# A change to a kernel

A Trainium2 kernel in Tile. Each change is traced through the code before it is run; then its result is given, and at the end why.

## The inputs

From the reference program:

~~~python
D_MODEL = 1024
BATCH = 1
SEQ = 1024
DEPTH = 1
DEC_BATCH = 8
DEC_SEQ = 8
PAST_LEN = 8192
PAGE_SIZE = 128
HEAD_DIM = 64
N_RET_HEADS = 8
RET_WIDTH = N_RET_HEADS * HEAD_DIM
N_SWA_HEADS = 8
N_SWA_KV = 2
SWA_GROUP = N_SWA_HEADS // N_SWA_KV
SWA_WIDTH = N_SWA_HEADS * HEAD_DIM
SWA_KV_WIDTH = N_SWA_KV * HEAD_DIM
MIX_WIDTH = RET_WIDTH + SWA_WIDTH
IN_WIDTH = 4 * RET_WIDTH + SWA_WIDTH + 2 * SWA_KV_WIDTH
D_FF = 4 * D_MODEL
WINDOW = 128
RET_CHUNK = 128
EPS = 1e-6
NEG_INF = -1e30
kernel_name = "hymba_retention_swa_sink_decode_step"
_drawn_inputs = setup_inputs
def setup_inputs(seed: int = 0) -> dict:
    key = jax.random.key(seed)
    ks = jax.random.split(key, 14)
    wb = min(WINDOW, PAST_LEN)
    f32 = jnp.float32
    return {
        "x_prompt": jax.random.normal(ks[0], (BATCH, SEQ, D_MODEL), f32),
        "x_sample": jax.random.normal(ks[1], (DEC_BATCH, DEC_SEQ, D_MODEL), f32),
        "state_ret": 0.5 * jax.random.normal(ks[2], (DEC_BATCH, N_RET_HEADS, HEAD_DIM, HEAD_DIM), f32),
        "cache_swa_k": jax.random.normal(ks[3], (DEC_BATCH, wb, N_SWA_KV, HEAD_DIM), f32),
        "cache_swa_v": jax.random.normal(ks[4], (DEC_BATCH, wb, N_SWA_KV, HEAD_DIM), f32),
        "norm_mix_gain": 1.0 + 0.02 * jax.random.normal(ks[5], (D_MODEL,), f32),
        "w_in": jax.random.normal(ks[6], (D_MODEL, IN_WIDTH), f32) * D_MODEL ** -0.5,
        "q_norm_gain": 1.0 + 0.02 * jax.random.normal(ks[7], (HEAD_DIM,), f32),
        "k_norm_gain": 1.0 + 0.02 * jax.random.normal(ks[8], (HEAD_DIM,), f32),
        "attn_sinks": jax.random.normal(ks[9], (N_SWA_HEADS,), f32),
        "w_out": jax.random.normal(ks[10], (MIX_WIDTH, D_MODEL), f32) * MIX_WIDTH ** -0.5,
        "norm_ffn_gain": 1.0 + 0.02 * jax.random.normal(ks[11], (D_MODEL,), f32),
        "w_up": jax.random.normal(ks[12], (D_MODEL, D_FF), f32) * D_MODEL ** -0.5,
        "w_down": jax.random.normal(ks[13], (D_FF, D_MODEL), f32) * D_FF ** -0.5,
    }
def setup_inputs(seed=0):
    import zlib
    import numpy as np
    out = dict(_drawn_inputs(seed))
    spreads = {}
    factors = {'q_norm_gain': 8.0, 'k_norm_gain': 2.961, 'norm_ffn_gain': 3.255, 'attn_sinks': 8.0}
    for name, (base, spread) in spreads.items():
        noise = np.random.default_rng([zlib.crc32(name.encode()), seed]).standard_normal(out[name].shape)
        drawn = base * np.exp(spread * noise) if base else spread * noise
        out[name] = __import__('jax').numpy.asarray(drawn.astype(out[name].dtype))
    for name, factor in factors.items():
        out[name] = (out[name] * factor).astype(out[name].dtype)
    return out
~~~

## The kernel

This version passes the check below. Parts that the changes do not touch are left out, as marked.

~~~python
from contextlib import ExitStack
import numpy as np
import concourse.bass as bass
import concourse.tile as tile
from concourse import mybir
from concourse._compat import with_exitstack
F32 = mybir.dt.float32
F32R = mybir.dt.float32r
AF = mybir.ActivationFunctionType
ALU = mybir.AluOpType
AX = mybir.AxisListType
PSUM = bass.MemoryType.PSUM
DRAM = bass.MemoryType.DRAM
TC_KW = {"schedule_with_timeline_sim": True}
P = 128
WARM = 18
T = 1088
NB = 8
Q = 272
CH = ((0, 384), (384, 384), (768, 320))
EPS = 1e-6
def tok_tile(t):
    off = 960 if t == 8 else t * 128
    c = min(off // 384, 2)
    return off, c, off - CH[c][0]
@with_exitstack
def hymba_layer(ctx: ExitStack, tc: tile.TileContext, a: dict, o: dict):
    nc = tc.nc
# ... lines 29 to 40 stand in the diff
        return t_
    def wload(src, kk, name, lo_eng="p", parts=2, after=()):
        hi = ring.tile([P, 2048], F32R, tag="whi", name=name + "_hi")
        lo = ring.tile([P, 2048], F32R, tag="wlo", name=name + "_lo")
        n = 2048 // parts
        after = list(after)
        for h in range(2):
            raw = ring.tile([P, 1024], F32, tag="raw", name=f"{name}_raw{h}", bufs=3)
            for q in range(0, 1024, n):
                nc.sync.dma_start(raw[:, q : q + n], src[:, h * 1024 + q : h * 1024 + q + n])
                if after:
                    load_x(*after.pop(0))
            for q in range(0, 1024, n):
                h_, l_ = (v[:, h * 1024 + q : h * 1024 + q + n] for v in (hi, lo))
                r_ = raw[:, q : q + n]
                nc.scalar.copy(h_, r_)
                eng = nc.vector if lo_eng[(2 * h + q // n) % len(lo_eng)] == "v" else nc.gpsimd
                eng.tensor_tensor(l_, r_, h_.bitcast(F32), ALU.subtract)
        return hi.rearrange("p (k n) -> p k n", k=kk), lo.rearrange("p (k n) -> p k n", k=kk)
# ... lines 60 to 64 left out
    xs = [slot3(6 + c, F32, f"x{c}", cw) for c, (c0, cw) in enumerate(CH)]
    def load_x(c, k, n):
        c0, cw = CH[c]
        nc.sync.dma_start(
            xs[c][:, k : k + n, :],
            a["xT"][:, 8 * c0 + k * cw : 8 * c0 + (k + n) * cw].rearrange("p (k n) -> p k n", k=n),
# ... lines 71 to 77 left out
    g_ffn = cload("g_ffn")
# ... lines 79 to 81 left out
    mhalf = const.tile([P, 1], F32, name="mhalf")
    nc.vector.memset(mhalf, -0.5)
    nsinks = const.tile([P, 9], F32, name="nsinks")
    nc.vector.tensor_scalar_mul(nsinks, sinks, -1.0)
    qg8 = const.tile([P, 1], F32, name="qg8")
    nc.vector.tensor_scalar_mul(qg8, qkg[:, 0:1], 0.125)
    halves2 = const.tile([P, 2], F32, name="halves2")
# ... lines 89 to 95 stand in the diff
    g_d = scratch.tile([P, 4, T], F32, name="g_d")
    ms_hi_d = scratch.tile([P, 4, T], F32, name="ms_hi_d")
    ms_lo_d = scratch.tile([P, 4, T], F32, name="ms_lo_d")
    mr_hi_d = scratch.tile([P, 4, T], F32, name="mr_hi_d")
    mr_lo_d = scratch.tile([P, 4, T], F32, name="mr_lo_d")
    y_d = scratch.tile([P, 4, 4, 2, Q], F32, name="y_d")
    u_d = [scratch.tile([P, 2, 2, 7, Q], F32, name=f"u_d{g}") for g in range(8)]
    def rsqrt_inplace(ap, n):
        nc.gpsimd.tensor_tensor(ap, ap, mhalf.broadcast_to([P, n]), ALU.pow)
    def split_scaled(src, gain, hi, lo):
        nc.scalar.activation(hi, src, AF.Copy, scale=gain)
        nc.vector.scalar_tensor_tensor(lo, src, gain, hi.bitcast(F32), ALU.mult, ALU.subtract)
    def square_sum(acc, src, k, nm, pool=False):
        cw = src.shape[-1]
        if pool:
            sq = acc if k == 0 else sp.tile([P, 384], F32, tag="qkst", name=f"sq{nm}_{k}")[:, :cw]
            nc.gpsimd.tensor_tensor(sq, src, src, ALU.mult)
            if k:
                nc.gpsimd.tensor_tensor(acc, acc, sq, ALU.add)
            return
        if k == 0:
            nc.scalar.activation(acc, src, AF.Square)
        else:
            sq = nt.tile([P, 512], F32, tag="ntmp", name=f"sq{nm}_{k}")
            nc.scalar.activation(sq[:, :cw], src, AF.Square)
            nc.vector.tensor_tensor(acc, acc, sq[:, :cw], ALU.add)
    def col_sums(out, src, rhs):
        for q in range(0, 128, 32):
            nc.tensor.matmul(out[q : q + 32], src[:, q : q + 32], rhs, start=True, stop=True)
    def inv_rms(acc, offs, rst, nm):
        n = len(offs)
        ps = psB.tile([P, 512], F32, tag="t2", name="psr" + nm)
        for i, r in enumerate(offs):
            col_sums(ps[:, i : i + 1], acc[:, r : r + 128], ones[:, 0:1])
        nc.vector.tensor_scalar(rst, ps[:, :n], 1.0 / 1024.0, EPS, ALU.mult, ALU.add)
        rsqrt_inplace(rst, n)
    def spread(c, rst, rsb):
        c0, cw = CH[c]
        n = min(cw, 1024 - c0) // 128
        nc.sync.dma_start(r_d[c0 : c0 + n * 128].rearrange("(t p) -> p t", p=128), rst[:, :n])
        if c == 2:
            nc.sync.dma_start(r_d[1024:1088].rearrange("(p t) -> p t", t=1), rst[64:128, n : n + 1])
        nc.sync.dma_start(rsb, r_d[c0 : c0 + cw].unsqueeze(0).broadcast_to([P, cw]))
    OFFS = ((0, 128, 256), (0, 128, 256), (0, 128, 192))
    def mm3(ps, lh, ll, rh, rl, first, last, more=False):
        nc.tensor.matmul(ps, lh, rh, start=first, stop=False, skip_group_check=more)
        nc.tensor.matmul(ps, ll, rh, start=False, stop=False, skip_group_check=more)
        nc.tensor.matmul(ps, lh, rl, start=False, stop=last, skip_group_check=more)
    psA = front.enter_context(tc.tile_pool(name="psA", bufs=3, space=PSUM))
    psB = front.enter_context(tc.tile_pool(name="psB", bufs=2, space=PSUM))
    wps = psB.tile([P, 512], F32, tag="t3", name="wps", bufs=1)
    for _ in range(WARM):
        nc.tensor.matmul(wps[:64, :64], ones, ones, start=True, stop=True)
    banks = ((psA, "mm", 3), (psB, "t1", 2), (psA, "mm", 3), (psB, "t2", 2), (psA, "mm", 3), (psB, "t1", 2), (psB, "t2", 2), (psB, "t3", 1))
    turn = [0]
    def bank(name):
        pool, tag, n = banks[turn[0] % 8]
        turn[0] += 1
        return pool.tile([P, 512], F32, tag=tag, bufs=n, name=name)
    hn = []
# ... lines 156 to 163 stand in the diff
    def proj_tok(t, w, ps):
        _, c, r = tok_tile(t)
        hi, lo = hn[c]
        for k in range(8):
# ... lines 168 to 177 stand in the diff
            lh, ll = (w[i][:, k, j * 128 : j * 128 + 128] for i in range(2))
            mm3(ps[:, :cw], lh, ll, hn[c][0][:, k, :], hn[c][1][:, k, :], k == 0, k == 7)
        return ps
    for c, (c0, cw) in list(enumerate(CH))[:2]:
        for k in range(8):
            square_sum(rsb[:, c0 : c0 + cw], xs[c][:, k, :], k, f"m{c}", c < 2)
    qs01 = slot(6, F32, "qs01").rearrange("p (j n) -> p j n", j=4)
    sl7, sl8 = slot(7, F32, "q2v"), None
# ... lines 186 to 188 left out
    q8 = sp.tile([P, 8, 4, 8], F32, tag="q8", name="q8", bufs=1)
    nc.vector.memset(q8s, 0.0)
    slopes = sp.tile([P, 8], F32, tag="slopes", name="slopes", bufs=1)
    for h in range(8):
        nc.gpsimd.memset(slopes[:, h : h + 1], -(2.0 ** -(h + 1)))
    dtab = sp.tile([P, 256], F32, tag="dtab", name="dtab", bufs=1)
    nslope = sp.tile([P, 1], F32, tag="nslope", name="nslope", bufs=1)
    for d_, s_ in ((dtab, "dtab"), (nslope, "nslope")):
        nc.sync.dma_start(d_, a[s_])
    k8 = sp.tile([P, 192], F32, tag="k8", name="k8", bufs=1)
    v8 = sp.tile([64, 128], F32, tag="v8", name="v8", bufs=1)
    rq = sp.tile([P, 8, 2, 4], F32, tag="rq", name="rq", bufs=1)
    nsl = sp.tile([P, 8, 2, 4], F32, tag="nsl", name="nsl", bufs=1)
    def inv_rms_q(c):
        t_ = slice(3 * c, min(3 * c + 3, 8))
        n = t_.stop - t_.start
        rt8 = rst[:, t_].unsqueeze(2).broadcast_to([P, n, 8])
        rqf, nslf = (v[:, t_].rearrange("p t h j -> p t (h j)") for v in (rq, nsl))
        nc.vector.tensor_tensor(rqf, rqf, rt8, ALU.mult)
        nc.vector.tensor_tensor(rqf, rqf, rt8, ALU.mult)
        nc.vector.tensor_scalar(rqf, rqf, 1.0 / 64.0, EPS, ALU.mult, ALU.add)
        rsqrt_inplace(rq[:, t_].rearrange("p t h j -> p (t h j)"), 8 * n)
        nc.vector.tensor_tensor(rqf, rqf, rt8, ALU.mult)
        nc.vector.reciprocal(nslf, rqf)
        nc.vector.tensor_tensor(nslf, nslf, slopes.unsqueeze(1).broadcast_to([P, n, 8]), ALU.mult)
    def proj_q(blk, w):
        for c, (c0, cw) in enumerate(CH):
            for jj in range(2):
                j = 2 * blk + jj
                ps = proj_feat(w, jj, c, bank("psq"))
                sq = nt.tile([P, 512], F32, tag="ntmp", name="sqq")
                nc.scalar.activation(sq[:, :cw], ps[:, :cw], AF.Square)
                n = min(cw, 1024 - c0)
                dst = qs01[:, j, c0 : c0 + cw] if c < 2 else qs2[:, j, :]
# ... lines 223 to 247 left out
    kl = sl8[:, 2048:3072]
    for c, (c0, cw) in enumerate(CH):
        acc = rsb[:, c0 : c0 + cw]
        inv_rms(acc, OFFS[c], rst[:, 3 * c : 3 * c + 3], f"m{c}")
    for c, (c0, cw) in enumerate(CH):
        spread(c, rst[:, 3 * c : 3 * c + 3], rsb[:, c0 : c0 + cw])
    w = wload(a["w_in"][2], 8, "wkv", "v")
    for t in range(9):
        off, c, r0 = tok_tile(t)
        rt = rst[:, t : t + 1]
        ps = proj_tok(t, w, psA.tile([P, 512], F32, tag="mm", name="pst"))
# ... lines 259 to 312 left out
    def softmax(s, n, sk, nsk, nm, scale=None):
# ... lines 314 to 321 left out
        for g in range(4):
            nc.scalar.activation(
                s[:, g, :], s[:, g, :], AF.Exp, bias=mx[:, g : g + 1],
                scale=1.0 if scale is None else scale[:, g : g + 1], accum_out=ss[:, g : g + 1],
# ... lines 326 to 336 left out
        for d_, m_ in ((ms_hi_d, mh), (ms_lo_d, ml)):
            nc.sync.dma_start(d_[:, :, t0 : t0 + n], m_[:, : 4 * n].bitcast(F32).rearrange("p (g n) -> p g n", g=4))
    def swa_block(c):
        pts = []
        mh = sp.tile([P, 512], F32R, tag="mh", name=f"mh{c}")
        ml = sp.tile([P, 512], F32R, tag="ml", name=f"ml{c}")
        k0 = max(c - 1, 0) * 128
        n = 128 if c == 0 else 256
        for kv in range(2):
            nm = f"p{c}_{kv}"
# ... lines 347 to 349 left out
            q_ = qs01[p_, :, c * 128 : c * 128 + 128] if c < 6 else qs2[p_, :, c * 128 - 768 : c * 128 - 640]
# ... lines 351 to 355 left out
                ps = psB.tile([P, 512], F32, tag="t1", name="sc" + nm)
# ... lines 357 to 389 left out
    for d_, s_ in ((kc, "kc"), (stab, "stab"), (vc, "vc")):
# ... lines 391 to 393 left out
    s8 = sp.tile([P, 4, 256], F32, tag="s", name="s8")[:, :, :192]
    for tt in range(2):
        ps = psB.tile([P, 512], F32, tag="t1", name="sc8")
        for t4 in (2 * tt, 2 * tt + 1):
# ... lines 398 to 409 left out
            nc.vector.scalar_tensor_tensor(
                s8[:, t4, :], stab[:, t4, :], nsl8[:, t4 : t4 + 1], ps[:, (t4 % 2) * 192 : (t4 % 2) * 192 + 192],
                ALU.mult, ALU.add,
            )
    softmax(s8, 192, sinks[:, 8:9].broadcast_to([P, 4]), nsinks[:, 8:9].broadcast_to([P, 4]), "s", rq8[:, 0:4])
    ptv = []
    for h, n in ((0, 128), (1, 64)):
        pp = transposed(s8, h * 128, n, "s")
        pt = nt.tile([P, 512], F32, tag="ntmp", name=f"pt8{h}")
        nc.vector.tensor_copy(pt[:n], pp[:n])
        ptv.append(pt.rearrange("p (t b k r) -> p t b k r", t=4, b=2, k=2))
    po8 = psB.tile([P, 512], F32, tag="t3", bufs=1, name="po8")
    rows = [slice(kv * 64, kv * 64 + 64) for kv in range(2)]
    for kv, p_ in enumerate(rows):
        nc.tensor.matmul(po8[p_, :256], v8[:, p_], ptv[1][0:64, :, :, kv, :], start=True, stop=False)
    for b in range(8):
        for kv, p_ in enumerate(rows):
# ... lines 427 to 429 left out
    mh = sp.tile([P, 512], F32R, tag="mh", name="mhs")
    ml = sp.tile([P, 512], F32R, tag="ml", name="mls")
    mhv, mlv = (v[:, :256].rearrange("p (g b i) -> p b g i", g=4, b=8) for v in (mh, ml))
    p8v = po8[:, :256].rearrange("p (b g i) -> p b g i", b=8, g=4)
    nc.scalar.copy(mhv, p8v)
    nc.vector.tensor_tensor(mlv, p8v, mhv.bitcast(F32), ALU.subtract)
    mix_store(mh, ml, 1024, 64)
    for blk in range(4):
        w = wload(a["w_in"][3 + blk], 8, f"wqk{blk}")
        dst = qr_d if blk < 2 else kr_d
        for j in range(2):
            m = (blk % 2) * 2 + j
            for c, (c0, cw) in enumerate(CH):
                ps = proj_feat(w, j, c, psA.tile([P, 512], F32, tag="mm", name="psf"))
                st = sp.tile([P, 384], F32, tag="qkst", name="qkst")
                nc.vector.tensor_tensor(st[:, :cw], ps[:, :cw], rsb[:, c0 : c0 + cw], ALU.mult)
                nc.sync.dma_start(dst[:, m, c0 : c0 + cw], st[:, :cw])
    for blk in range(2):
        w = wload(a["w_in"][7 + blk], 8, f"wg{blk}")
        for j in range(2):
            for c, (c0, cw) in enumerate(CH):
                ps = proj_feat(w, j, c, psA.tile([P, 512], F32, tag="mm", name="psg"))
                st = sp.tile([P, 384], F32, tag="qkst", name="gst")[:, :cw]
# ... lines 453 to 467 stand in the diff
    w_v = [wload(a["w_in"][9 + i], 8, f"wv{i}") for i in range(2)]
    decs = rp.tile([P, 48], F32, tag="decs", name="decs", bufs=1)
    nc.sync.dma_start(decs, a["decs"])
    kdec, kdec8, sdec, sdec8, bmask = (
        decs[:, 0:8], decs[:, 8:16], decs[:, 16:20], decs[:, 20:24], decs[:, 24:32])
    sl8b = slot(8, F32, "s0v")
    s0 = sl8b[:, :2048].rearrange("p (q b e) -> p q b e", q=4, b=8)
    nc.sync.dma_start(s0, a["s0"])
    mixtok8 = rp.tile([P, 512], F32, tag="mixtok8", name="mixtok8", bufs=1)
    state = None
    states = [rp.tile([P, 4, 2, 64], F32, tag=f"state{i}", name=f"state{i}", bufs=1) for i in range(2)]
    for st_ in states:
        nc.gpsimd.memset(st_, 0.0)
    intra = rp.tile([P, 8, 128], F32, tag="intra", name="intra", bufs=1)
    qdec = rp.tile([P, 4, 128], F32, tag="qdec", name="qdec", bufs=1)
    nc.sync.dma_start(intra, a["intraP"])
    nc.sync.dma_start(qdec, a["qdecP"])
    sl7b = slot(7, F32, "tabS")
    intraS = sl7b[:, :1024].rearrange("p (h n) -> p h n", h=8)
    qdecS = sl7b[:, 1024:1280].rearrange("p (q n) -> p q n", q=4)
    qdm = sl7b[:, 1280:1792].rearrange("p (q b h n) -> p q b h n", q=4, b=4, h=2)
    oc = sl7b[:, 1792:2304].rearrange("p (h n) -> p h n", h=8)
    ident2 = sl7b[:, 2304:2368]
    nc.sync.dma_start(intraS, a["intraS"])
# ... lines 492 to 505 stand in the diff
            for hh in range(2):
                ps = psB.tile([P, 512], F32, tag="t1", name="rs" + nm)
                p0 = hh * 64
                for p_ in range(4):
                    nc.tensor.matmul(
                        ps[64:128, p_ * 64 : p_ * 64 + 64], kt[p0 : p0 + 64, p_, 64:128], qt[p0 : p0 + 64, p_, 64:128],
                        start=True, stop=True,
                    )
                pt = rp.tile([P, 4, 128], F32, tag="rpt", name="rpt" + nm, bufs=3)
# ... lines 515 to 520 left out
        else:
            nc.scalar.copy(kh, kt)
            nc.gpsimd.tensor_tensor(kl, kt, kh.bitcast(F32), ALU.subtract)
            for hh in range(2):
                q_ = slice(hh * 64, hh * 64 + 64)
                nc.scalar.copy(qbh[q_, :, hh, :], qt[q_])
                nc.vector.tensor_tensor(qbl[q_, :, hh, :], qt[q_], qbh[q_, :, hh, :].bitcast(F32), ALU.subtract)
            for i in range(2):
                ps = psB.tile([P, 512], F32, tag="t1", name="rs" + nm)
                for p_ in (2 * i, 2 * i + 1):
                    cc = (p_ % 2) * 256
                    mm3(ps[:, cc : cc + 256], kh[:, p_, :], kl[:, p_, :], qbh[:, p_, :, :], qbl[:, p_, :, :], True, True)
                pt = rp.tile([P, 4, 128], F32, tag="rpt", name="rpt" + nm, bufs=3)
# ... lines 534 to 537 left out
        pk = psB.tile([P, 512], F32, tag="t2", name="pk" + nm)
        for p_ in range(4):
            nc.tensor.transpose(pk[:, p_ * 128 : p_ * 128 + 128], kt[:, p_, :], ident)
        kd = rp.tile([P, 512], F32, tag="kd", name="kd" + nm, bufs=1)
        nc.vector.tensor_tensor(
            kd.rearrange("p (h d) -> p h d", h=8), pk.rearrange("p (h d) -> p h d", h=8),
            (kdec8 if t == 8 else kdec).unsqueeze(2).broadcast_to([P, 8, 64]), ALU.mult,
# ... lines 545 to 548 left out
        po = psB.tile([P, 512], F32, tag="t3", bufs=1, name="ro" + nm)
        for h in range(8):
            for q_ in (slice(64, 128),) if t == 8 else (slice(0, 64), slice(64, 128)):
                nc.tensor.matmul(
                    po[q_, h * 64 : h * 64 + 64], pts[h][rr, q_], vt[rr, h * 64 : h * 64 + 64],
                    start=h == 0, stop=h == 7 and t == 0,
                )
        if t == 8:
            for hh in range(2):
                r_ = slice(hh * 64, hh * 64 + 64)
                nc.gpsimd.tensor_tensor(
                    qdm[r_, :, :, hh, :], qt[r_, :, 64:128].rearrange("p q (b n) -> p q b n", b=4),
                    qdecS[r_].rearrange("p q (b n) -> p q b n", b=4), ALU.mult,
                )
            pc = psB.tile([P, 512], F32, tag="t2", name="pc" + nm)
# ... lines 564 to 578 left out
            for p_ in range(4):
                pu = psB.tile([P, 512], F32, tag="t2", name="pu" + nm)
                for hh in range(2):
                    h = 2 * p_ + hh
                    vx = sl8b[:, 2048 + hh * 512 : 2560 + hh * 512]
                    nc.gpsimd.tensor_tensor(
                        vx[64:128].rearrange("p (b e) -> p b e", b=8),
                        vt[64:128, h * 64 : h * 64 + 64].unsqueeze(1).broadcast_to([64, 8, 64]),
                        bmask[64:128].unsqueeze(2).broadcast_to([64, 8, 64]), ALU.mult,
# ... lines 588 to 593 left out
                nc.vector.scalar_tensor_tensor(sv, sv, sdec8[:, p_ : p_ + 1], pu, ALU.mult, ALU.add)
            nc.sync.dma_start(o["s0"], s0)
        else:
            if cross:
                qd = rp.tile([P, 4, 128], F32, tag="qd", name="qd" + nm, bufs=1)
                nc.gpsimd.tensor_tensor(qd, qt, qdec, ALU.mult)
# ... lines 600 to 604 left out
            pu = psB.tile([P, 512], F32, tag="t2", name="pu" + nm)
            for h in range(8):
                q_ = slice((h % 2) * 64, (h % 2) * 64 + 64)
                nc.tensor.matmul(
                    pu[q_, (h // 2) * 64 : (h // 2) * 64 + 64], kd[:, h * 64 : h * 64 + 64], vt[:, h * 64 : h * 64 + 64],
# ... lines 610 to 612 left out
            new = states[t % 2]
            for hh in range(2):
                q_ = slice(hh * 64, hh * 64 + 64)
                if t == 0:
                    nc.vector.tensor_copy(new[q_, :, hh, :], puv[q_])
                else:
                    for p_ in range(4):
                        nc.vector.scalar_tensor_tensor(
                            new[q_, p_, hh, :], state[q_, p_, hh, :], sdec[q_, p_ : p_ + 1], puv[q_, p_, :],
                            ALU.mult, ALU.add,
                        )
            state = new
            if t == NB - 1:
                for hh in range(2):
                    nc.sync.dma_start(o["st"][hh * 64 : hh * 64 + 64], state[hh * 64 : hh * 64 + 64, :, hh, :])
        sq = rp.tile([P, 512], F32, tag="osq", name="osq" + nm, bufs=1)
        nc.scalar.activation(sq[rr], po[rr], AF.Square)
        r = rp.tile([P, 8], F32, tag="orr", name="orr" + nm)
# ... lines 631 to 637 stand in the diff
        )
        return mt, gt
    def mix_block(t, mt, gt):
        off, c, r0 = tok_tile(t)
        d0 = 64 if t == 8 else 0
        pm = psB.tile([P, 512], F32, tag="t2", name="pm")
        for p_ in range(4):
            nc.tensor.transpose(
                pm[:, p_ * 128 + d0 : p_ * 128 + 128], mt[d0:, p_ * 128 : p_ * 128 + 128], ident[d0:, d0:]
            )
        src = pm.rearrange("p (k n) -> p k n", k=4)[:, :, d0:]
        hi, lo = (mixb[:, t % 3, i, :, d0:] for i in range(2))
        g_ = gt[:, :, d0:]
        nc.vector.tensor_tensor(g_, src, g_, ALU.mult)
        nc.scalar.copy(hi, g_)
        nc.gpsimd.tensor_tensor(lo, g_, hi.bitcast(F32), ALU.subtract)
# ... lines 654 to 751 stand in the diff
        nc.vector.tensor_scalar(rf, ps[:, :5], 1.0 / 1024.0, EPS, ALU.mult, ALU.add)
        rsqrt_inplace(rf, 5)
        c0 = 2 * Q * s
        nc.sync.dma_start(r_d[c0 : c0 + 512].rearrange("(t p) -> p t", p=128), rf[:, :4])
        nc.sync.dma_start(r_d[c0 + 512 : c0 + 544].rearrange("(p t) -> p t", t=1), rf[96:128, 4:5])
# ... lines 757 to 799 stand in the diff
            t_ = held[n, s]
            nc.vector.tensor_tensor(t_, t_, bank_, ALU.add)
            return t_
        def act(t_, src, s, h, dst):
            nc.vector.scalar_tensor_tensor(t_, src, 0.0, rsf[:, s, h, :], ALU.max, ALU.mult)
            nc.scalar.activation(dst, t_, AF.Square)
        for i in PROD:
            w = next(gen)
            for s in range(2):
                bk, first = home[i][0][s], home[i][1]
                for k in range(4):
                    lh, ll = (w[:, j, k * 128 : k * 128 + 128] for j in range(2))
                    rh, rl = (ops[RIGHT[i]][s][j][:, k, :] for j in range(2))
                    mm3(bk, lh, ll, rh, rl, first and k == 0, k == 3, not first)
                if i in (1, 6, 7):
                    t_ = held[i, s] = tq(f"m{i}", s)
# ... lines 816 to 823 stand in the diff
                    act(tq("v", s), bk, s, 0, rt[s][:, B21, :])
                    held["v", s] = None
                if i == 3:
                    t_ = add(6, s, bk)
                    r12 = mid.tile([P, Q], F32, tag="r12", name=f"r12{fp}_{s}", bufs=2)
                    act(t_, t_, s, 1, r12)
                    r = rt[s]
                    sub = lambda o_, p_, q_: nc.gpsimd.tensor_tensor(o_, p_, q_, ALU.subtract)
                    sub(r[:, T1, :], r12, r[:, B11, :])
                    sub(r[:, T2, :], r[:, B22, :], r[:, T1, :])
                    sub(r[:, T3, :], r[:, B22, :], r12)
                    sub(r[:, T4, :], r[:, B21, :], r[:, T2, :])
                    nc.sync.dma_start(u_d[fp // 2][:, fp % 2, s, :, :], r)
# ... lines 837 to 898 stand in the diff
    i = np.arange(128, dtype=f)
    diff = i[None, :] - i[:, None]
    intra = np.where(diff >= 0, np.exp(lg[:, None, None] * np.maximum(diff, 0)), 0).astype(f) * f(0.125)
    intraP = np.ascontiguousarray(intra.transpose(1, 0, 2))
    intraS = np.zeros((128, 8, 128), f)
    for b in range(8):
# ... lines 905 to 941 left out
_OUTS = {
    "yT": (128, 4, 4, 2, Q), "kp": (128, 128), "vp": (128, 128), "kc": (128, 8, 128), "vc": (120, 8, 128),
    "vc_new": (64, 128), "s0": (128, 4, 8, 64), "st": (128, 4, 64),
}
def _layout(inp):
# ... lines 947 to 949 left out
    ar["xT"] = np.concatenate(
        [xa[c0 : c0 + cw].reshape(cw, 8, 128).transpose(2, 1, 0).reshape(128, 8 * cw) for c0, cw in CH], axis=1
    )
    ar["xY"] = xa.reshape(2, 544, 8, 128).transpose(3, 0, 2, 1)
# ... lines 954 to 998 left out
~~~

## The check

Each version is built for the chip and then run in the instruction-level simulator with its race detector on. The run must end, and the outputs must be finite and agree with the reference within bounds. A version can fail by a data race, a semaphore race, a deadlock, NaN or inf, wrong values, a read of memory that it has not written, or a refusal by the build. The simulator fills memory that was never written with NaN and refuses most reads of bytes that still belong to an earlier tile. Tile gives a tile its slot at its first write; tiles of one tag take their slots in the order in which the code first writes them, while other ready work may be reordered; a deadlock over slots is found when the kernel is built.

## Change 1, to the kernel above

~~~diff
--- before.py
+++ after.py
@@ -29,12 +29,17 @@
     const = ctx.enter_context(tc.tile_pool(name="const", bufs=1))
     front = ExitStack()
     slots = front.enter_context(tc.tile_pool(name="slots", bufs=1))
-    ring = front.enter_context(tc.tile_pool(name="ring", bufs=2))
+    proj = ExitStack()
+    hnp = proj.enter_context(tc.tile_pool(name="hn", bufs=1, side="right", reuse_waits="tile"))
+    ring = proj.enter_context(tc.tile_pool(name="ring", bufs=2, side="right", reuse_waits="tile"))
     scratch = ctx.enter_context(tc.tile_pool(name="scratch", bufs=1, space=DRAM))
     def slot(i, dt, name):
         return slots.tile([P, 3072], dt, tag=f"s{i}", name=name)
     def slot3(i, dt, name, cw):
         return slot(i, dt, name)[:, : 8 * cw].rearrange("p (k n) -> p k n", k=8)
+    def hn_tile(x, c, cw):
+        t_ = hnp.tile([P, 8 * cw], F32R, tag=f"hn{x}{c}", name=f"hn{x}{c}")
+        return t_.rearrange("p (k n) -> p k n", k=8)
     def cload(name):
         t_ = const.tile(list(a[name].shape), F32, name="c_" + name)
         nc.sync.dma_start(t_, a[name])
@@ -89,7 +94,8 @@
     nc.gpsimd.memset(halves2, 0.0)
     for h in range(2):
         nc.gpsimd.memset(halves2[h * 64 : h * 64 + 64, h : h + 1], 1.0)
-    nt = front.enter_context(tc.tile_pool(name="nt", bufs=3))
+    attn = ExitStack()
+    nt = attn.enter_context(tc.tile_pool(name="nt", bufs=3))
     qr_d = scratch.tile([P, 4, T], F32, name="qr_d")
     kr_d = scratch.tile([P, 4, T], F32, name="kr_d")
     r_d = scratch.tile([T], F32, name="r_d")
@@ -156,8 +162,7 @@
     rst = const.tile([P, 9], F32, name="rst")
     rsb = nt.tile([P, T], F32, tag="rsb", name="rsb", bufs=1)
     for c, (c0, cw) in enumerate(CH):
-        hi = slot3(2 * c, F32R, f"hnh{c}", cw)
-        lo = slot3(2 * c + 1, F32R, f"hnl{c}", cw)
+        hi, lo = hn_tile("h", c, cw), hn_tile("l", c, cw)
         for k in range(8):
             split_scaled(xs[c][:, k, :], g_mix[:, k : k + 1], hi[:, k, :], lo[:, k, :])
         hn.append((hi, lo))
@@ -168,10 +173,7 @@
             lh, ll = hi[:, k, r : r + 128], lo[:, k, r : r + 128]
             mm3(ps[:, :256], lh, ll, w[0][:, k, :], w[1][:, k, :], k == 0, k == 7)
         return ps
-    first = ExitStack()
-    fp = first.enter_context(tc.tile_pool(name="first", bufs=1))
-    swa = ExitStack()
-    sp = swa.enter_context(tc.tile_pool(name="swa", bufs=2))
+    sp = attn.enter_context(tc.tile_pool(name="swa", bufs=2))
     def proj_feat(w, j, c, ps):
         cw = CH[c][1]
         for k in range(8):
@@ -453,15 +455,17 @@
                 nc.vector.tensor_tensor(st, ps[:, :cw], rsb[:, c0 : c0 + cw], ALU.mult)
                 nc.scalar.activation(st, st, AF.Silu)
                 nc.sync.dma_start(g_d[:, 2 * blk + j, c0 : c0 + cw], st)
-    swa.close()
+    attn.close()
     ret = ExitStack()
     rp = ret.enter_context(tc.tile_pool(name="ret", bufs=2, reuse_waits="tile"))
     def ret_load(t):
         off = tok_tile(t)[0]
-        qt, kt = ((fp if t == 8 else rp).tile([P, 4, 128], F32, tag=n, name=f"{n}{t}") for n in ("qt", "kt"))
+        qt, kt = (
+            rp.tile([P, 4, 128], F32, tag=n + "8" * (t == 8), name=f"{n}{t}", bufs=1 + (t < 8)) for n in ("qt", "kt")
+        )
         nc.sync.dma_start(qt, qr_d[:, :, off : off + 128])
         nc.sync.dma_start(kt, kr_d[:, :, off : off + 128])
-        gt = rp.tile([P, 4, 128], F32, tag="gt", name=f"gt{t}")
+        gt = rp.tile([P, 4, 128], F32, tag="gt", name=f"gt{t}", bufs=4)
         nc.sync.dma_start(gt, g_d[:, :, off : off + 128])
         return qt, kt, gt
     loaded8 = ret_load(8)
@@ -492,14 +496,17 @@
     nc.sync.dma_start(qdecS, a["qdecS"])
     nc.gpsimd.memset(sl7b[:, 1280:2304], 0.0)
     nc.vector.tensor_tensor(ident2, ident[:, 0:64], ident[:, 64:128], ALU.add)
+    vts = {}
+    def value_block(t):
+        vt = vts[t] = rp.tile([P, 512], F32, tag="vt", name=f"vtr{t}", bufs=6)
+        for i in range(2):
+            ps = proj_tok(t, w_v[i], psA.tile([P, 512], F32, tag="mm", name="pst"))
+            nc.scalar.activation(vt[:, i * 256 : i * 256 + 256], ps[:, :256], AF.Copy, scale=rst[:, t : t + 1])
     def retention_block(t):
         nonlocal state
         off, _, _ = tok_tile(t)
         nm = f"r{t}"
-        vt = nt.tile([P, 512], F32, tag="ntmp", name="vt" + nm)
-        for i in range(2):
-            ps = proj_tok(t, w_v[i], psA.tile([P, 512], F32, tag="mm", name="pst"))
-            nc.scalar.activation(vt[:, i * 256 : i * 256 + 256], ps[:, :256], AF.Copy, scale=rst[:, t : t + 1])
+        vt = vts[t]
         qt, kt, gt = loaded8 if t == 8 else ret_load(t)
         pts = []
         if t == 8:
@@ -631,7 +638,7 @@
         nc.vector.tensor_reduce(r[rr], sq[rr].rearrange("p (h d) -> p h d", h=8), AX.X, ALU.add)
         nc.vector.tensor_scalar(r[rr], r[rr], 1.0 / 64.0, EPS, ALU.mult, ALU.add)
         nc.gpsimd.tensor_tensor(r[rr], r[rr], mhalf[rr].broadcast_to([nr, 8]), ALU.pow)
-        mt = mixtok8 if t == 8 else rp.tile([P, 512], F32, tag="mt", name="mt" + nm, bufs=1)
+        mt = mixtok8 if t == 8 else rp.tile([P, 512], F32, tag="mt", name="mt" + nm)
         nc.vector.tensor_tensor(
             mt[rr].rearrange("p (h d) -> p h d", h=8), po[rr].rearrange("p (h d) -> p h d", h=8),
             r[rr].unsqueeze(2).broadcast_to([nr, 8, 64]), ALU.mult,
@@ -654,98 +661,75 @@
         for d_, m_ in ((mr_hi_d, hi), (mr_lo_d, lo)):
             nc.sync.dma_start(d_[:, :, off + d0 : off + 128], m_.bitcast(F32))
     mixb = slot(6, F32R, "mixb").rearrange("p (t i k n) -> p t i k n", t=3, i=2, k=4)
-    mt8 = retention_block(8)
-    sl8c = slot(8, F32R, "qkb")
-    qbh, qbl = (sl8c[:, i : i + 1024].rearrange("p (q h n) -> p q h n", q=4, h=2) for i in (0, 1024))
-    kh, kl = (sl8c[:, i : i + 512].rearrange("p (q n) -> p q n", q=4) for i in (2048, 2560))
-    nc.scalar.copy(
-        sl8c[:, :2048].rearrange("p (r n) -> p r n", r=4),
-        states[0].rearrange("p q h e -> p (q h e)").unsqueeze(1).broadcast_to([P, 4, 512]),
-    )
-    for t in range(8):
-        mix_block(t, *retention_block(t))
-    mix_block(8, *mt8)
-    ret.close()
-    first.close()
-    front.close()
-    PROD = (1, 2, 6, 5, 7, 4, 3)
-    B11, B21, B22, T1, T2, T3, T4 = range(7)
-    RIGHT = {1: B11, 2: B21, 3: B22, 4: T4, 5: T1, 6: T2, 7: T3}
     def pool(name, bufs=1, side=None, space=None):
         kw = {"space": space} if space else {}
         return tc.tile_pool(name=name, bufs=bufs, side=side, reuse_waits="tile", **kw)
-    psM = ctx.enter_context(pool("psM", 8, space=PSUM))
-    def bank(name):
-        return psM.tile([P, 512], F32, tag="b", name=name)[:, :Q]
-    mw = ctx.enter_context(pool("mw"))
-    rsf = mw.tile([P, 2, 2, Q], F32, tag="rsf", name="rsf")
-    opx = ExitStack()
-    opp = opx.enter_context(pool("ops", side="right"))
-    ops = [
-        [[opp.tile([P, 4, Q], F32R, tag=f"op{i}{s}{x}", name=f"op{i}_{s}{x}") for x in "hl"] for s in range(2)]
-        for i in range(7)
-    ]
     def halve(hi, lo, src, lo_eng):
         nc.scalar.copy(hi, src)
         lo_eng.tensor_tensor(lo, src, hi.bitcast(F32), ALU.subtract)
     def wsplit(src, tag, name, lo_eng):
-        w = mid.tile([P, 2, 512], F32R, tag="wb", name=name, bufs=4) if tag == "wb" else mw.tile(
-            [P, 2, 512], F32R, tag="wa", name=name, bufs=4)
+        w = (mid if tag == "wb" else mw).tile([P, 2, 512], F32R, tag=tag, name=name, bufs=4)
         halve(w[:, 0, :], w[:, 1, :], src, lo_eng)
         return w
     def rawload(src, name, tag="raw", pl=None):
         raw = (pl or mw).tile([P, 1024], F32, tag=tag, name=name, bufs=3)
         nc.sync.dma_start(raw, src)
         return raw
-    def out_proj(s):
-        mix = {}
-        for n, d_ in (("ah", ms_hi_d), ("al", ms_lo_d), ("rh", mr_hi_d), ("rl", mr_lo_d)):
-            mix[n] = mid.tile([P, 4, 2, Q], F32R, tag="mix", name=f"mix{n}{s}", bufs=4)
+    mix, acc, fs = {}, {}, {}
+    def mix_load(s, half, pl):
+        for x, d_ in zip("hl", (ms_hi_d, ms_lo_d) if half == "a" else (mr_hi_d, mr_lo_d)):
+            t_ = mix[s, half + x] = pl.tile([P, 4, 2, Q], F32R, tag=f"mix{half}{x}", name=f"mix{half}{x}{s}")
             nc.sync.dma_start(
-                mix[n].bitcast(F32).rearrange("p k h n -> p k (h n)"), d_[:, :, 2 * Q * s : 2 * Q * s + 2 * Q]
+                t_.bitcast(F32).rearrange("p k h n -> p k (h n)"), d_[:, :, 2 * Q * s : 2 * Q * s + 2 * Q]
             )
-        acc = mid.tile([P, 2, Q], F32, tag="acc", name=f"acc{s}")
-        keep = []
-        for m in range(8):
-            raw = rawload(a["w_out"][m], f"wo{s}_{m}_raw")
-            w = [wsplit(raw[:, i * 512 : i * 512 + 512], "wa", f"wo{s}_{m}_{i}", nc.vector) for i in range(2)]
-            y = mid.tile([P, 2, Q], F32, tag="y", name=f"y{s}_{m}", bufs=3)
-            nc.sync.dma_start(y.rearrange("p h n -> p (h n)"), a["xY"][:, s, m, :])
-            for h in range(2):
-                ps = bank("pso")
-                for k in (4, 5, 6, 7, 0, 1, 2, 3):
-                    lh, ll = (w[k // 4][:, i, k % 4 * 128 : k % 4 * 128 + 128] for i in range(2))
-                    mh, ml = (mix[("r" if k < 4 else "a") + x][:, k % 4, h, :] for x in "hl")
-                    mm3(ps, lh, ll, mh, ml, k == 4, k == 3)
-                nc.vector.tensor_tensor(y[:, h, :], ps, y[:, h, :], ALU.add)
-            kk, k2 = m % 4, m // 4
-            nc.sync.dma_start(y_d[:, 2 * k2 : 2 * k2 + 2, kk, s, :], y)
-            f = mid.tile([P, 2, Q], F32, tag=f"f{min(m, 4)}", name=f"f{s}_{m}", bufs=1 + m // 4)
-            nc.vector.tensor_scalar(f, y, g_ffn[:, m : m + 1], None, ALU.mult)
-            if m == 0:
-                nc.scalar.activation(acc, y, AF.Square)
-            else:
-                nc.scalar.activation(y, y, AF.Square)
-                nc.vector.tensor_tensor(acc, acc, y, ALU.add)
-            def put(i, src):
-                halve(ops[i][s][0][:, kk, :], ops[i][s][1][:, kk, :], src, nc.vector)
-            if k2 == 0:
-                keep.append(f)
-                put(B11, f[:, 0, :])
-                nc.gpsimd.tensor_tensor(f[:, 0, :], f[:, 1, :], f[:, 0, :], ALU.subtract)
-                put(T1, f[:, 0, :])
-            else:
-                put(B21, f[:, 0, :])
-                put(B22, f[:, 1, :])
-                b12, t1 = keep[kk][:, 1, :], keep[kk][:, 0, :]
-                nc.gpsimd.tensor_tensor(t1, f[:, 1, :], t1, ALU.subtract)
-                put(T2, t1)
-                nc.gpsimd.tensor_tensor(f[:, 0, :], f[:, 0, :], t1, ALU.subtract)
-                put(T4, f[:, 0, :])
-                nc.gpsimd.tensor_tensor(f[:, 1, :], f[:, 1, :], b12, ALU.subtract)
-                put(T3, f[:, 1, :])
+    def out_proj(s, m, psum):
+        raw = rawload(a["w_out"][m], f"wo{s}_{m}_raw")
+        w = [wsplit(raw[:, i * 512 : i * 512 + 512], "wa", f"wo{s}_{m}_{i}", nc.vector) for i in range(2)]
+        y = om.tile([P, 2, Q], F32, tag="y", name=f"y{s}_{m}", bufs=2)
+        nc.sync.dma_start(y.rearrange("p h n -> p (h n)"), a["xY"][:, s, m, :])
+        for h in range(2):
+            ps = psum()
+            for k in (4, 5, 6, 7, 0, 1, 2, 3):
+                lh, ll = (w[k // 4][:, i, k % 4 * 128 : k % 4 * 128 + 128] for i in range(2))
+                mh, ml = (mix[s, ("r" if k < 4 else "a") + x][:, k % 4, h, :] for x in "hl")
+                mm3(ps, lh, ll, mh, ml, k == 4, k == 3)
+            nc.vector.tensor_tensor(y[:, h, :], ps, y[:, h, :], ALU.add)
+        kk, k2 = m % 4, m // 4
+        nc.sync.dma_start(y_d[:, 2 * k2 : 2 * k2 + 2, kk, s, :], y)
+        if m > 5 and s == 0:
+            f = mx0.tile([P, 2, Q], F32, tag=f"f{m}", name=f"f{s}_{m}")
+        else:
+            f = om.tile([P, 2, Q], F32, tag=f"f{min(m, 4)}", name=f"f{s}_{m}", bufs=1 + m // 4)
+        fs[s, m] = f
+        nc.vector.tensor_scalar(f, y, g_ffn[:, m : m + 1], None, ALU.mult)
+        if m == 0:
+            acc[s] = om.tile([P, 2, Q], F32, tag="acc", name=f"acc{s}")
+            nc.scalar.activation(acc[s], y, AF.Square)
+        else:
+            nc.scalar.activation(y, y, AF.Square)
+            nc.vector.tensor_tensor(acc[s], acc[s], y, ALU.add)
+    def operands(s, m):
+        kk, k2 = m % 4, m // 4
+        f = fs[s, m]
+        def put(i, src):
+            halve(ops[i][s][0][:, kk, :], ops[i][s][1][:, kk, :], src, nc.vector)
+        if k2 == 0:
+            put(B11, f[:, 0, :])
+            nc.gpsimd.tensor_tensor(f[:, 0, :], f[:, 1, :], f[:, 0, :], ALU.subtract)
+            put(T1, f[:, 0, :])
+        else:
+            put(B21, f[:, 0, :])
+            put(B22, f[:, 1, :])
+            b12, t1 = fs[s, kk][:, 1, :], fs[s, kk][:, 0, :]
+            nc.gpsimd.tensor_tensor(t1, f[:, 1, :], t1, ALU.subtract)
+            put(T2, t1)
+            nc.gpsimd.tensor_tensor(f[:, 0, :], f[:, 0, :], t1, ALU.subtract)
+            put(T4, f[:, 0, :])
+            nc.gpsimd.tensor_tensor(f[:, 1, :], f[:, 1, :], b12, ALU.subtract)
+            put(T3, f[:, 1, :])
+    def norm(s):
         ps = psM.tile([P, 512], F32, tag="b", name=f"psr{s}")
-        accf = acc.rearrange("p h n -> p (h n)")
+        accf = acc[s].rearrange("p h n -> p (h n)")
         for i, r in enumerate((0, 128, 256, 384, 416)):
             col_sums(ps[:, i : i + 1], accf[:, r : r + 128], ones[:, 0:1])
         rf = (rst, nsinks)[s][:, 0:5]
@@ -757,43 +741,97 @@
         nc.sync.dma_start(
             rsf[:, s, :, :].rearrange("p h n -> p (h n)"), r_d[c0 : c0 + 544].unsqueeze(0).broadcast_to([P, 544])
         )
-    mid = None
+    for t in (8, 0, 1, 2):
+        value_block(t)
+    mt8 = retention_block(8)
+    sl8c = slot(8, F32R, "qkb")
+    qbh, qbl = (sl8c[:, i : i + 1024].rearrange("p (q h n) -> p q h n", q=4, h=2) for i in (0, 1024))
+    kh, kl = (sl8c[:, i : i + 512].rearrange("p (q n) -> p q n", q=4) for i in (2048, 2560))
+    nc.scalar.copy(
+        sl8c[:, :2048].rearrange("p (r n) -> p r n", r=4),
+        states[0].rearrange("p q h e -> p (q h e)").unsqueeze(1).broadcast_to([P, 4, 512]),
+    )
+    held = {}
+    for t in range(5):
+        if t < 5:
+            value_block(t + 3)
+        held[t] = retention_block(t)
+        if t:
+            mix_block(t - 1, *held[t - 1])
+    proj.close()
+    mw = ctx.enter_context(pool("mw", side="right"))
+    rsf = mw.tile([P, 2, 2, Q], F32, tag="rsf", name="rsf")
     ox = ExitStack()
-    mid = ox.enter_context(pool("o"))
-    for s in range(2):
-        out_proj(s)
+    om = ox.enter_context(pool("o", side="right"))
+    mxA = ox.enter_context(pool("mxA", side="right"))
+    mx0x = ExitStack()
+    mx0 = mx0x.enter_context(pool("mx0", side="right"))
+    mix_load(0, "a", mx0)
+    mix_load(1, "a", mxA)
+    mix_block(4, *held[4])
+    mix_load(0, "r", mx0)
+    early = lambda: psA.tile([P, 512], F32, tag="mm", name="pso")[:, :Q]
+    for t in (5, 6, 7):
+        mt = retention_block(t)
+        for m in (2 * t - 10, 2 * t - 9):
+            out_proj(0, m, early)
+        mix_block(t, *mt)
+    mix_block(8, *mt8)
+    for m in (6, 7):
+        out_proj(0, m, early)
+    ret.close()
+    front.close()
+    PROD = (1, 2, 6, 5, 7, 4, 3)
+    B11, B21, B22, T1, T2, T3, T4 = range(7)
+    RIGHT = {1: B11, 2: B21, 3: B22, 4: T4, 5: T1, 6: T2, 7: T3}
+    psM = ctx.enter_context(pool("psM", 8, space=PSUM))
+    def bank(name):
+        return psM.tile([P, 512], F32, tag="b", name=name)[:, :Q]
+    opx = ExitStack()
+    ops = [[None, None] for _ in range(7)]
+    def operand_tiles(s):
+        opp = opx.enter_context(pool(f"ops{s}", side="left"))
+        for i in PROD:
+            ops[RIGHT[i]][s] = [
+                opp.tile([P, 4, Q], F32R, tag=f"op{i}{x}", name=f"op{RIGHT[i]}_{s}{x}") for x in "hl"
+            ]
+    late = lambda: bank("pso")
+    operand_tiles(0)
+    for m in range(8):
+        operands(0, m)
+    mx0x.close()
+    operand_tiles(1)
+    mix_load(1, "r", ox.enter_context(pool("mxR", side="right")))
+    for m in range(8):
+        out_proj(1, m, late)
+        operands(1, m)
+        if m == 1:
+            norm(0)
     ox.close()
-    mid = ctx.enter_context(pool("u"))
-    def left(src, name, lo_eng, s_eng, raw_tag="raw", raw_pool=None, s_tag="S", s_pool=None, tags=("wa", "wb")):
-        def stile(i):
-            return (s_pool or mid).tile([P, 512], F32, tag=s_tag, name=f"{name}_s{i}", bufs=4)
-        n = [0]
-        def out(x, i):
-            n[0] += 1
-            return wsplit(x, tags[n[0] % len(tags)], f"{name}_w{i}", lo_eng)
+    mid = ctx.enter_context(pool("u", side="right"))
+    def left(order, src, name, lo_eng, raw_tag="raw", raw_pool=None, s_tag="S", s_pool=None, tags=("wa", "wb")):
         r1 = rawload(src[:, :1024], f"{name}_r1", raw_tag, raw_pool)
         r2 = rawload(src[:, 1024:], f"{name}_r2", raw_tag, raw_pool)
         a11, a12, a21, a22 = r1[:, :512], r1[:, 512:], r2[:, :512], r2[:, 512:]
-        yield out(a11, 1)
-        yield out(a12, 2)
-        s1, s2 = stile(1), stile(2)
-        s_eng.tensor_tensor(s1, a21, a22, ALU.add)
-        s_eng.tensor_tensor(s2, s1, a11, ALU.subtract)
-        yield out(s2, 6)
-        yield out(s1, 5)
-        s3 = stile(3)
-        s_eng.tensor_tensor(s3, a11, a21, ALU.subtract)
-        yield out(s3, 7)
-        yield out(a22, 4)
-        s4 = stile(4)
-        s_eng.tensor_tensor(s4, a12, s2, ALU.subtract)
-        yield out(s4, 3)
+        have = {1: a11, 2: a12, 4: a22}
+        def comb(i, p_, q_, op):
+            t_ = have[i] = (s_pool or mid).tile([P, 512], F32, tag=s_tag, name=f"{name}_s{i}", bufs=4)
+            nc.gpsimd.tensor_tensor(t_, p_, q_, op)
+        for n, i in enumerate(order):
+            if i in (5, 6) and 5 not in have:
+                comb(5, a21, a22, ALU.add)
+                comb(6, have[5], a11, ALU.subtract)
+            if i == 7:
+                comb(7, a11, a21, ALU.subtract)
+            if i == 3:
+                comb(3, a12, have[6], ALU.subtract)
+            yield wsplit(have[i], tags[n % len(tags)], f"{name}_w{i}", lo_eng)
     def up(fp):
-        gen = left(a["w_up"][fp], f"wu{fp}", nc.vector, nc.gpsimd)
+        gen = left(PROD, a["w_up"][fp], f"wu{fp}", nc.vector)
         x, y, z = ([bank(f"ps{n}{s}") for s in range(2)] for n in "xyz")
         home = {1: (x, True), 2: (y, True), 6: (x, False), 5: (z, True), 7: (x, False), 4: (x, False), 3: (z, False)}
         rt = [mid.tile([P, 7, Q], F32, tag="rt", name=f"rt{fp}_{s}", bufs=2) for s in range(2)]
-        held = {}
+        held, wait = {}, []
         def tq(n, s):
             return mid.tile([P, Q], F32, tag="tq", name=f"{n}{fp}_{s}", bufs=10)
         def add(n, s, bank_):
@@ -816,8 +854,14 @@
                     nc.scalar.copy(t_, bk)
                 if i == 2:
                     t_ = add(1, s, bk)
-                    act(t_, t_, s, 0, rt[s][:, B11, :])
+                    wait.append((t_, t_, s, 0, rt[s][:, B11, :]))
+                    if fp or s == 0:
+                        act(*wait.pop())
+                    else:
+                        norm(1)
                 if i == 7:
+                    if wait:
+                        act(*wait.pop())
                     t_ = add(7, s, z[s])
                     act(t_, t_, s, 1, rt[s][:, B22, :])
                 if i == 4:
@@ -837,62 +881,52 @@
     for fp in range(16):
         up(fp)
     opx.close()
-    dn = ctx.enter_context(pool("dn", side="right"))
-    accs = {i: dn.tile([P, 4, 2, Q], F32, tag=f"a{i}", name=f"a{i}") for i in range(1, 8)}
-    h22 = dn.tile([P, 4, 2, Q], F32, tag="h22", name="h22")
-    QUAD = {2: 0, 3: 1, 4: 2}
+    dn = ctx.enter_context(pool("dn", side="left"))
+    DOWN = (1, 6, 7, 4, 5, 3, 2)
+    INTO = {1: 0, 6: 1, 7: 3, 4: 2, 5: 3, 3: 1, 2: 0}
+    accs, done = {}, set()
     for g in range(8):
         gens = [
-            left(a["w_down"][2 * g], f"wd{g}a", nc.gpsimd, nc.gpsimd, tags=("wa",)),
-            left(a["w_down"][2 * g + 1], f"wd{g}b", nc.gpsimd, nc.gpsimd, "rawb", dn, "Sb", dn, ("wb",)),
+            left(DOWN, a["w_down"][2 * g + 1], f"wd{g}b", nc.gpsimd, "rawb", dn, "Sb", dn, ("wb",)),
+            left(DOWN, a["w_down"][2 * g], f"wd{g}a", nc.gpsimd, tags=("wa",)),
         ]
-        order = PROD if g < 7 else (1, 6, 7, 5, 2, 4, 3)
-        made = {i: [] for i in PROD}
-        if g == 7:
-            order = PROD
-        for i in order:
-            ws = [next(gen) for gen in gens]
+        banks = {}
+        for i in DOWN:
+            ws = [next(gen) for gen in gens][::-1]
             ur = dn.tile([P, 2, 2, Q], F32, tag="ur", name=f"ur{g}_{i}", bufs=2)
             nc.sync.dma_start(ur, u_d[g][:, :, :, RIGHT[i], :])
             uu = [dn.tile([P, 2, 2, Q], F32R, tag=f"u{x}", name=f"u{x}{g}_{i}", bufs=2) for x in "hl"]
-            halve(uu[0], uu[1], ur, nc.vector)
-            acc = accs[i]
-            if g == 0 and i in QUAD:
-                nc.sync.dma_start(acc, y_d[:, QUAD[i], :, :, :])
+            if g == 0 and i == 1:
+                for f in range(2):
+                    halve(uu[0][:, f], uu[1][:, f], ur[:, f], nc.vector)
+            else:
+                halve(uu[0], uu[1], ur, nc.vector)
+            q_ = INTO[i]
+            if q_ not in accs:
+                accs[q_] = dn.tile([P, 4, 2, Q], F32, tag=f"a{q_}", name=f"a{q_}")
+            first = i in (1, 5, 2)
             for m in range(4):
                 for s in range(2):
-                    ps = bank("psd")
+                    if first:
+                        banks[m, s] = bank("psd")
+                    ps = banks[m, s]
                     for f in range(2):
                         lh, ll = (ws[f][:, j, m * 128 : m * 128 + 128] for j in range(2))
-                        mm3(ps, lh, ll, uu[0][:, f, s, :], uu[1][:, f, s, :], f == 0, f == 1)
-                    if g == 0 and i not in QUAD:
-                        nc.scalar.copy(acc[:, m, s, :], ps)
+                        mm3(ps, lh, ll, uu[0][:, f, s, :], uu[1][:, f, s, :], first and f == 0, f == 1, not first)
+                    to = accs[q_][:, m, s, :]
+                    if (q_, m, s) not in done:
+                        done.add((q_, m, s))
+                        nc.scalar.copy(to, ps)
                     else:
-                        nc.vector.tensor_tensor(acc[:, m, s, :], acc[:, m, s, :], ps, ALU.add)
-            if g == 7:
-                plus = lambda e, o_, p_: [
-                    e.tensor_tensor(accs[o_][:, m], accs[o_][:, m], accs[p_][:, m], ALU.add) for m in range(4)
-                ]
-                if i == 2:
-                    plus(nc.gpsimd, 2, 1)
-                    nc.sync.dma_start(o["yT"][:, 0], accs[2])
-                if i == 6:
-                    plus(nc.vector, 6, 1)
-                if i == 5:
-                    plus(nc.vector, 5, 6)
-                    plus(nc.gpsimd, 3, 5)
-                if i == 7:
-                    plus(nc.vector, 6, 7)
-                    plus(nc.gpsimd, 4, 6)
-                    plus(nc.vector, 5, 7)
-                    nc.sync.dma_start(h22, y_d[:, 3, :, :, :])
-                    nc.gpsimd.tensor_tensor(h22, h22, accs[5], ALU.add)
-                    nc.sync.dma_start(o["yT"][:, 3], h22)
-                if i == 4:
-                    nc.sync.dma_start(o["yT"][:, 2], accs[4])
-                if i == 3:
-                    for m in range(4):
-                        nc.sync.dma_start(o["yT"][:, 1, m], accs[3][:, m])
+                        nc.vector.tensor_tensor(to, to, ps, ALU.add)
+                if g == 7 and i in (5, 4, 3, 2):
+                    nc.sync.dma_start(o["yT"][:, q_, m], accs[q_][:, m])
+        for n in range(16):
+            if n * 6 // 16 + 1 == g:
+                yt = dn.tile([P, 2, Q], F32, tag="yt", name=f"yt{n}", bufs=2)
+                nc.sync.dma_start(yt, y_d[:, n // 4, n % 4, :, :])
+                to = accs[n // 4][:, n % 4]
+                nc.vector.tensor_tensor(to, to, yt, ALU.add)
 def _tables():
     f = np.float32
     lg = np.log(f(1.0) - f(2.0) ** (f(-5.0) - np.arange(8, dtype=f))).astype(f)
~~~

### Trace

1. The hunks in diff order.
- Pools: `hnp` and `ring` move to the right side under `proj`; `hn_tile` replaces slots 0 to 5.
- `nt` and `swa` go under `attn`; `rsb` stays in `nt`.
- `first` disappears; `attn.close()` replaces `swa.close()`.
- `ret_load`: tags `qt8`, `kt8`, and `gt` with 4 buffers.
- `value_block` writes `vt`, 6 buffers, in `rp`; `mt` goes from 1 to 2 buffers.
- The output projection is split into `mix_load`, `out_proj`, `operands`, `norm`; half 0 runs on `psA` during retention.
- New right pools `mw`, `o`, `mxA`, `mx0`, `mxR`; left pools `ops0`, `ops1`.
- `left` takes an order; `up(0)` calls `norm(1)`.
- The down products are chained in PSUM, with four `accs` and `yt`.

2. Names. Can `wsplit` fail because `mid` is unset during `out_proj`? `(mid if tag == "wb" else mw)` evaluates only `mw` for "wa". `om`, `mx0`, `psM` and `rsf` are each assigned before the first call that uses them.

3. Value blocks. The calls are t = 8, 0, 1, 2, then 3 to 7 inside `range(5)`, nine in all, each before its `retention_block`. The seventh `vt` (t=5, at loop trip 2) comes after retention 8 has consumed the first. At trip 4 the values for 4, 5, 6, 7 are live, within six. `proj.close()` follows value block 7, the last user of `hn` and `w_v`. Closed.

4. `gt` and `mt`. `gt8` stays live to the end, with `gt` of t and t-1: three of four. The old code held `gt8` in one of two buffers and cycled the other eight through the second, so slots come from a free pool. `mt` of t-1 and t are live together: two of two.

5. Mix loads. `mix_load(0, "r")` reads columns 0 to 543; `mix_block(4)` has stored up to 639. The `a` halves were stored by the attention phase. `mix_load(1, "r")` follows `mix_block(8)`. Each read is traced after its write.

6. `acc`. The tag has one buffer: does `acc[1]`, first written in `out_proj(1, 0)`, block `norm(0)` after m=1? `norm(0)` reads only `acc[0]` and needs a fifth bank of eight in `psM`. `y` has two buffers, so m=1 can proceed while the Square for m=0 waits. `norm(0)` can then be scheduled and frees the slot. No cycle.

7. `norm(1)` is called in `up(0)` after `ox.close()`, though `acc[1]` lives in `om`. Tiles of `u` that land on it must wait for its last reader, which is `norm(1)`. `norm(1)` needs a bank whose order follows `y[1]`, hence the first `wb` tile. `rt` is not needed for it. Taking either side as the growth direction, `acc` lands under `rt` or under the third and fourth `wb` buffers, not the first. How the builder treats a read after closing is not printed; this stays a risk.

8. Down chain. Order 1, 6, 7, 4 accumulates in the eight banks: `accs[0]` takes product 1, `accs[1]` 1+6, `accs[3]` 1+6+7, `accs[2]` 1+6+7+4. Then 5 starts fresh into `accs[3]`, 3 is added to 5 for `accs[1]`, and 2 starts fresh into `accs[0]`. Those are the sums that the old `plus` lines made. `start` is set only for f=0 of a first product, one group per bank, which fits the `first_mm` rule of the Trainium skill's PSUM page. `yt` blocks 0 to 15 land in g = 1 to 6, before the stores of g = 7.

9. Space, bytes per partition. The tightest moment is the retention loop before `proj.close()`, when slots, `hn`, `ring`, `ret` and `const` are all open.
- slots: tags s6, s7, s8, 3 × 12288 = 36864.
- `hn`: 2 × 8 × 1088 × 4 = 69632.
- `ring`: whi 16384 + wlo 16384 + raw 12288 = 45056.
- Subtotal 151552.

10. `ret`, printed tags only:
- decs 192, mixtok8 2048, states 4096, intra 4096, qdec 2048: 12480.
- rpt 3 × 2048 = 6144, kd 2048, qd 2048, osq 2048, orr 64: 12352.
- qt and kt 8192, qt8 and kt8 4096, gt 8192, mt 4096, vt 12288: 36864.
- Sum 61696.

Total 151552 + 61696 = 213248, before `const`. `const` holds `ident`, used as 128 columns (512 bytes), `ones`, used as 64 columns (256), and `rst`, `nsinks`, gains and others: about 1 KiB more. The real figure is near 214.3 KB.

11. The limit. The Trainium skill's SBUF page gives 224 KiB active less 16 KiB of descriptor scratch, about 208 KiB, which is 212992. Does the passing code contradict that? Its retention phase: 9 × 12288 + 45056 + nt 10496 + first 4096 + ret 39168 = 209408. Its output projection: ops 121856 + mw 33024 + (mix 34816, acc 2176, y 6528, f 13056) 56576 = 211456. With about 1.2 KB of `const` that is about 212.6 KB, just under 212992, so the passing kernel agrees with that limit.

12. Are the tags in steps 9 and 10 truly open together? `attn.close()` has returned `nt` and `swa`, and those are not counted. `ring` and `hn` stay open through the loop over t = 0 to 4, and every `ret` tag is requested by the cross term at t=1, on the left. Left and right pools share one partition, so the sides must not meet. The overrun is 256 bytes without `const` and well over 1 KB with it.

13. Other phases. After `proj.close()`: 36864 + 61696 + mw 33024 + o 19584 + mxA 17408 + mx0 39168 = 207744, which fits. Half 1: 121856 + 33024 + 19584 + 17408 + 17408 = 209280, which fits. `u`: 121856 + 33024 + 50688 = 205568, which fits. Only the retention moment goes over.

14. Weighing. The sum in steps 9 to 12 is independent of schedule and comes at build; it rests on the skill's approximate figure, which the old peak supports. The read of `acc[1]` after its pool closes ranks second. Data flow elsewhere closes. The forecast is a refusal for space, with doubt left for a slightly larger usable limit.

Verdict before the run: the build refuses it (chance of passing: 39 in 100).

### Result

The version was refused by the build.

~~~text
ValueError: Not enough space for pool "ret" with 60.25 kb per partition, max_allocated=0 in MemoryType.SB. There was 58.6875 kb per partition left
  Pool allocated at kernel.py:460
  line 1030, in kernel: hymba_layer(tc, a, o)
~~~

## Trying a fix

Steps 9 to 12 found this. Pool "ret" asks for 60.25 kb, their 61696 bytes, against 58.6875 kb left: 1600 bytes short. One 2048-byte buffer suffices. The new `vt` tag has six; step 3 counts four live values, so five keep the run-ahead and one spare.

~~~diff
--- before.py
+++ after.py
@@ -499,5 +499,5 @@
     vts = {}
     def value_block(t):
-        vt = vts[t] = rp.tile([P, 512], F32, tag="vt", name=f"vtr{t}", bufs=6)
+        vt = vts[t] = rp.tile([P, 512], F32, tag="vt", name=f"vtr{t}", bufs=5)
         for i in range(2):
             ps = proj_tok(t, w_v[i], psA.tile([P, 512], F32, tag="mm", name="pst"))
~~~

`ret` falls to 59648 bytes, 58.25 kb, leaving 448 bytes. Value blocks 8, 0, 1, 2 and 3 fill five slots; block 4 takes the one that retention 8 freed, and later blocks find blocks 0 to 2 already consumed, so no slot cycle arises. The later pools fit by step 13. The main doubt is the second fault that step 14 ranks next: `norm(1)` reads `acc[1]` after `ox.close()`. Left-out lines may also still use `nt`. Chance of passing: 66 in 100.

The patched version deadlocked.

~~~text
DeadlockException: Deadlock detected!
Tile wu1_r2_6330 (needed by I-6331, InstDMACopy from kernel.py::676) is waiting for a slot of tag 'raw' of pool 'mw' (bufs=3); all of that tag's slots are held by wu0_r1_6045, wu0_r2_6047, wu1_r1_6328.
If the tiles on a line above must be live at the same time, raise bufs= for their tag or give some of them another tag.
  line 1029, in kernel: with tile.TileContext(nc, **TC_KW) as tc:
~~~

### A second try, on top of the first

The space fault is gone and a second one, which it hid, shows. `wu1_r2` waits because `wu0_r1` and `wu0_r2` stay held. A `wb` split that cannot start explains both: product 2 reads `wu0_r1`, product 4 reads `wu0_r2`. Pool "u" opens on the bytes of closed "o", but `norm(1)` in `up(0)` still reads `acc[1]` there. If the slot that the first `wb` takes covers `acc[1]`, it waits for `norm(1)`; `psr1` follows the banks `y[0]` and `y[1]` in tag "b", and these need that `wb` tile. The message prints no addresses, so this overlap is likely, not shown. With ascending tags the fourth `wb` buffer covers it. A repair has to keep `acc[1]` off reused bytes. Pool `mw` outlives `norm(1)`, so the change's late call stays.

~~~diff
--- before.py
+++ after.py
@@ -704,5 +704,5 @@
         nc.vector.tensor_scalar(f, y, g_ffn[:, m : m + 1], None, ALU.mult)
         if m == 0:
-            acc[s] = om.tile([P, 2, Q], F32, tag="acc", name=f"acc{s}")
+            acc[s] = mw.tile([P, 2, Q], F32, tag="acc", name=f"acc{s}")
             nc.scalar.activation(acc[s], y, AF.Square)
         else:
~~~

No tile of `u` can wait for `norm(1)` now, so the `wb`, `y`, `psr1` ring is open. While "o" is open, totals stay. With `u` open, the sum is ops 121856, mw 35200 and u 52864, counting `r12`: 209920 bytes. The first message implies about 211648 bytes after `const`, so 1728 remain. The single `acc` buffer still passes through `norm(0)`. Doubt remains over the inferred slot and over the down phase, not yet reached. Chance of passing: 77 in 100.

The patched version passed the check.

The run shows both faults gone, but not which `u` tile had covered `acc[1]`; the patched version was not run on a chip. "No tile of `u` can wait for `norm(1)` now" is too wide: product 2's `act` for s=1 still writes `rt[1]` from `rsf`, which `norm(1)` fills; only the wait for bytes went. "A repair has to keep `acc[1]` off reused bytes" is too strict: calling `norm(1)` before `ox.close()`, as the old code did, would open the ring as well, since `psr1` would then come before the banks of `up(0)`. The patch cures both faults, giving up one spare `vt` buffer and holding 2176 bytes in `mw` to the end.

## Why change 1 failed

A pool's whole reservation must fit, when the pool is allocated, beside every pool still open. The build states that rule. Before the change `ret` took 39168 bytes, which fitted even beside the nine slots, `ring`, `nt` and `first`.

The second rule is that tiles of a later pool placed on the bytes of a closed one wait for the last use of the earlier tile. That last use must therefore not depend, through data or through the order of one tag's first writes, on the tile that waits. Before the change the norm of each half stood at the end of its `out_proj`, ahead of `ox.close()`, so no tile of "u" and no bank of `up(0)` came before it.

On a chip. The build refuses this version, so no program exists and nothing reaches a chip.

The trace in hindsight. The forecast was right for the version as handed over: it was refused for space, and steps 9 to 12 decided it. The size of `const` was a guess there, since its tiles are partly left out, and the message settles the doubt about a larger usable limit.

Step 13 is false in "`u`: 121856 + 33024 + 50688 = 205568": the printed tags `wb` 16384, `S` 8192, `rt` 15232, `tq` 10880 and `r12` 2176 give 52864, so 207744, which still fits. The same omission of `r12` shifts the estimate in step 7: with it counted, ascending tags put `acc` under the fourth `wb` buffer alone, not under the third and fourth.

Step 7 found the read of `acc[1]` after its pool closes and kept it as a risk, which the deadlock after the first try bears out. Its guess "not the first" about the `wb` buffers took an order of slots that nothing printed guarantees. In the patched version `acc` lies in `mw`, which stays open past `norm(1)`.

To carry over. When a change adds buffers to one pool and moves the closing of others, add up in bytes every pool still open where the enlarged pool is allocated, not where its last tile is used. When it moves a read past the closing of the tile's pool, check that the read needs nothing from the tiles that will reuse those bytes.
